# A change to a kernel

A Trainium2 kernel in Tile. Each change is traced through the code before it is run; then its result is given, and at the end why.

## The inputs

From the reference program:

~~~python
D_MODEL = 1024
BATCH = 1
SEQ = 256
DEPTH = 1
GLA_HEADS = 4
GLA_DK = D_MODEL // 2
GLA_DV = D_MODEL
GLA_DKH = GLA_DK // GLA_HEADS
GLA_DVH = GLA_DV // GLA_HEADS
GATE_RANK = 16
GATE_TAU = 16.0
CHUNK = 64
CONV_DIM = D_MODEL
CONV_WIDTH = 3
IN_SIZES = (GLA_DK, GLA_DK, GLA_DV, GATE_RANK, GLA_DV, CONV_DIM, CONV_DIM, CONV_DIM, D_MODEL, D_MODEL)
IN_COLS = sum(IN_SIZES)
IN_SPLITS = tuple(int(s) for s in np.cumsum(IN_SIZES)[:-1])
N_GROUPS = 8
EXPERTS_PER_GROUP = 8
N_EXPERTS = N_GROUPS * EXPERTS_PER_GROUP
TOP_K = 2
D_EXPERT = D_MODEL // 2
MOE_BLOCK = 256
EPS = 1e-6
kernel_name = "hybrid_gla_shortconv_hiermoe_adaln"
_drawn_inputs = setup_inputs
def setup_inputs(seed: int = 0) -> dict:
    key = jax.random.key(seed)
    ks = jax.random.split(key, 24)
    D, L = D_MODEL, DEPTH
    def nrm(k, shape, scale):
        return jax.random.normal(k, shape, jnp.float32) * scale
    return {
        "x": nrm(ks[0], (BATCH, SEQ, D), 1.0),
        "c": nrm(ks[1], (BATCH, D), 1.0),
        "mod_w": nrm(ks[2], (L, D, 6 * D), 0.5 * D ** -0.5),
        "mod_b": nrm(ks[3], (L, 6 * D), 0.02),
        "norm1_g": 1.0 + nrm(ks[4], (L, D), 0.02),
        "w_in": nrm(ks[5], (L, D, IN_COLS), D ** -0.5),
        "gate_w2": nrm(ks[6], (L, GATE_RANK, GLA_DK), GATE_RANK ** -0.5),
        "gate_b": nrm(ks[7], (L, GLA_DK), 0.1),
        "gla_norm_g": 1.0 + nrm(ks[8], (L, GLA_DV), 0.02),
        "conv_w": nrm(ks[9], (L, CONV_WIDTH, CONV_DIM), CONV_WIDTH ** -0.5),
        "w_gla_out": nrm(ks[10], (L, GLA_DV, D), GLA_DV ** -0.5),
        "w_conv_out": nrm(ks[11], (L, CONV_DIM, D), CONV_DIM ** -0.5),
        "w_out": nrm(ks[12], (L, D, D), D ** -0.5),
        "norm2_g": 1.0 + nrm(ks[13], (L, D), 0.02),
        "router_group_w": nrm(ks[14], (L, D, N_GROUPS), D ** -0.5),
        "router_group_b": nrm(ks[15], (L, N_GROUPS), 0.01),
        "router_expert_w": nrm(ks[16], (L, D, N_EXPERTS), D ** -0.5),
        "router_expert_b": nrm(ks[17], (L, N_EXPERTS), 0.01),
        "expert_w1": nrm(ks[18], (L, N_EXPERTS, D, D_EXPERT), D ** -0.5),
        "expert_w3": nrm(ks[19], (L, N_EXPERTS, D, D_EXPERT), D ** -0.5),
        "expert_w2": nrm(ks[20], (L, N_EXPERTS, D_EXPERT, D), D_EXPERT ** -0.5),
        "final_norm_g": 1.0 + nrm(ks[21], (D,), 0.02),
    }
def setup_inputs(seed=0):
    import zlib
    import numpy as np
    out = dict(_drawn_inputs(seed))
    spreads = {}
    factors = {'norm1_g': 5.977,
     'gate_w2': 3.72,
     'gate_b': 8.0,
     'gla_norm_g': 64.0,
     'norm2_g': 24.999,
     'router_group_b': 64.0,
     'router_expert_b': 64.0,
     'final_norm_g': 7.704}
    for name, (base, spread) in spreads.items():
        noise = np.random.default_rng([zlib.crc32(name.encode()), seed]).standard_normal(out[name].shape)
        drawn = base * np.exp(spread * noise) if base else spread * noise
        out[name] = __import__('jax').numpy.asarray(drawn.astype(out[name].dtype))
    for name, factor in factors.items():
        out[name] = (out[name] * factor).astype(out[name].dtype)
    return out
~~~

## The kernel

This version passes the check below. Parts that the changes do not touch are left out, as marked.

~~~python
from contextlib import ExitStack
import concourse.bass as bass
import concourse.tile as tile
from concourse import mybir
from concourse._compat import with_exitstack
F32 = mybir.dt.float32
F32R = mybir.dt.float32r
BF = mybir.dt.bfloat16
I32 = mybir.dt.int32
U32 = mybir.dt.uint32
AF = mybir.ActivationFunctionType
OP = mybir.AluOpType
AX = mybir.AxisListType
D = 1024
KT = 8
TOK = 256
TT = 2
H = 4
NE = 64
CAP = 32
EPG = 4
NGRP = NE // EPG
NU = 12
NOV = 15
EPS = 1e-6
CB, CN1, CN2, CGG, CCW, CGB, NCOL = 0, 48, 56, 64, 72, 96, 100
class Stream:
    def __init__(self, nc, pool, ring, blocks, units):
        self.nc, self.pool, self.ring, self.blocks, self.units = nc, pool, ring, blocks, units
        self.nb, self.at, self.left = 0, {}, [0] * (ring.shape[1] // 4)
        self.tiles, self.tags, self.n = {}, {}, 0
    def bfree(self, i):
        if self.nb < len(self.blocks):
            key, src = self.blocks[self.nb]
            self.nb += 1
            self.at[key] = i
            self.nc.sync.dma_start(self.ring[:, i], src)
            return
        self.left[i // 4] += 1
        if self.left[i // 4] == 4:
            self.free(i // 4)
    def block(self, *key):
        return self.ring[:, self.at[key]]
    def bdone(self, *key):
        self.bfree(self.at.pop(key))
    def slot(self, tag):
        if isinstance(tag, int):
            return self.ring[:, 4 * tag:4 * tag + 4].rearrange("p a b -> p (a b)")
        return self.pool.tile([128, 4096], F32, name="unit", tag=tag)
    def free(self, tag):
        if self.n == len(self.units):
            return
        key, pieces = self.units[self.n]
        self.n += 1
        t = self.slot(tag)
        self.tiles[key], self.tags[key] = t, tag
        for dst, src in pieces:
            self.nc.sync.dma_start(dst(t), src)
    def done(self, key, keep=False):
        tag = self.tags.pop(key)
        del self.tiles[key]
        if not keep:
            self.free(tag)
        return tag
@with_exitstack
def trunk_kernel(ctx: ExitStack, tc: tile.TileContext, xT: bass.AP, c: bass.AP, modw: bass.AP,
                 cols: bass.AP, win: bass.AP, wgd: bass.AP, gw2: bass.AP, wr: bass.AP,
                 rb: bass.AP, fg: bass.AP, ew: bass.AP, out: bass.AP):
    nc = tc.nc
    V, S, T, G = nc.vector, nc.scalar, nc.tensor, nc.gpsimd
    sm = ctx.enter_context(tc.tile_pool(name="sm", bufs=1))
    big = ctx.enter_context(tc.tile_pool(name="big", bufs=1))
    pm = ctx.enter_context(tc.tile_pool(name="pm", bufs=1, space=bass.MemoryType.PSUM))
    pz_cm = tc.tile_pool(name="pz", bufs=1, space=bass.MemoryType.PSUM)
    pz = pz_cm.__enter__()
    ctx.enter_context(tc.manual_schedule())
    rot = {"m": 0, "z": 0}
    mring = [0, 1]
    def mt(*shape):
        i = mring[rot["m"] % len(mring)]
        rot["m"] += 1
        return pm.tile([128, *(shape or (512,))], F32, name="m", tag=f"M{i}")
    def zt(*shape):
        i = rot["z"] % 4
        rot["z"] += 1
        return pz.tile([128, *(shape or (2, TOK))], F32, name="z", tag=f"Z{i}")
    def bcast_rows(ap, n):
        return bass.AP(tensor=ap.tensor, offset=ap.offset, ap=[[0, 128], [1, n]])
    def fl(t):
        return t.rearrange("p a b -> p (a b)")
    worder = ["v0", "v1", "q", "k", "r0", "r1", "c0", "c1", "h0", "h1", "b0", "b1",
              "a0", "a1", "g0", "g1", "A0", "A1", "C0", "C1", "O0", "O1"]
    wpos = {n: i for i, n in enumerate(worder)}
    items = [("vA", "v0", i) for i in range(4)] + [("qA", "q", 0), ("qA", "q", 1)]
    items += [("vB", "v1", i) for i in range(4)] + [("qB", "q", 2), ("qB", "q", 3)]
    for n in worder[3:]:
        items += [(n[0], n, i) for i in range(4)]
    mods = [*range(21, 23), *range(27, 34), *range(46, 64), 64, 65, 66, 67, 68]
    assert len(mods) == 32
    mod_at = {b: (4 + n // 4, n % 4) for n, b in enumerate(mods)}
    blocks = []
    for j in range(len(items) + 3):
        if j < len(items):
            kind, n, i = items[j]
            if kind[0] == "v":
                o = 2 * (kind == "vB")
                blocks += [(("m", o, i), modw[o, :, 1024 * i:1024 * i + 1024]),
                           (("m", o + 1, i), modw[o + 1, :, 1024 * i:1024 * i + 1024])]
            blocks.append((("w", n, i), win[wpos[n], :, 1024 * i:1024 * i + 1024]))
        if j - 3 in mod_at:
            m, i = mod_at[j - 3]
            blocks.append((("m", m, i), modw[m, :, 1024 * i:1024 * i + 1024]))
    units = []
    last = NGRP - 1
    for g in range(NGRP):
        for u in range(NU):
            if g < last or u < KT:
                units.append((("e", g, u), [(lambda t: t, ew[g, u])]))
                continue
            hh, fp = (u - KT) // 2, (u - KT) % 2
            pieces = []
            for i in range(2):
                f = KT + 2 * fp + i
                src = ew[g, f].rearrange("p (j d) -> p j d", j=EPG)[:, :, 512 * hh:512 * hh + 512]
                pieces.append((lambda t, i=i: t[:, 2048 * i:2048 * i + 2048].rearrange("p (j d) -> p j d", j=EPG),
                               src))
            units.append((("e", g, u), pieces))
    ring = big.tile([128, 16, 1024], F32, name="ring", tag="R")
    st = Stream(nc, big, ring, blocks, units)
    def unit(*u):
        return st.tiles[u].rearrange("p (b k) -> p b k", b=4)
    xt = big.tile([128, 4, 1024], F32, name="xt", tag="T5")
    cB, scr = xt[:, 2], xt[:, 3]
    xres = xt[:, 0:2].rearrange("p a (k t) -> p (a k) t", t=TOK)
    for i in range(2):
        nc.sync.dma_start(xres[:, 4 * i:4 * i + 4], xT[:, 4 * i:4 * i + 4])
    nc.sync.dma_start(cB, bcast_rows(c, D))
    colt = sm.tile([128, NCOL], F32, name="colt")
    S.dma_start(colt, cols)
    e11 = big.tile([128, 4096], F32, name="e11", tag="T11")
    smask = e11[:, 0:1024]
    wgt = e11[:, 1024:1280].rearrange("p (k r) -> p k r", k=KT)
    gw2t = e11[:, 1536:2048]
    gdt = e11[:, 2048:2304]
    jp = e11[:, 3072:3200].bitcast(I32)
    gt2 = sm.tile([128, 1024], F32, name="gt")
    wrt = gt2[:, 0:576].rearrange("p (k e) -> p k e", k=KT)
    rbt = gt2[:, 576:648]
    for i in range(16):
        st.bfree(i)
    G.iota(jp, pattern=[[1, 128]], base=0, channel_multiplier=-1)
    onesf = sm.tile([128, 128], F32, name="onesf")
    V.memset(onesf, 1.0)
    epsc = sm.tile([128, 1], F32, name="epsc")
    V.memset(epsc, EPS)
    onec = onesf[:, 0:1]
    ident = sm.tile([128, 128], F32, name="ident")
    V.tensor_scalar(ident, jp, 0.0, None, op0=OP.is_equal)
    cmask = sm.tile([128, 128], I32, name="cmask")
    V.tensor_scalar(cmask, jp, 0.0, None, op0=OP.is_ge)
    V.memset(cmask[0:64, 64:128], 0)
    tri = sm.tile([128, 128], BF, name="tri")
    V.tensor_scalar(tri, jp, 0.0, None, op0=OP.is_gt)
    onesb = sm.tile([128, 128], BF, name="onesb")
    V.memset(onesb, 1.0)
    io = sm.tile([128, 128], F32, name="io")
    G.iota(io, pattern=[[1, 128]], base=0, channel_multiplier=0, allow_small_or_imprecise_dtypes=True)
    iog = sm.tile([128, NGRP + 4], F32, name="iog")
    G.iota(iog, pattern=[[128, NGRP + 4]], base=0, channel_multiplier=0,
           allow_small_or_imprecise_dtypes=True)
    G.memset(smask, 1.0)
    G.memset(smask.rearrange("p (c t) -> p c t", t=64)[:, :, 0:1], 0.0)
    P1 = sm.tile([128, 2, TT, 128], F32, name="P1")
    G.memset(P1, 0.0)
    for h in range(H):
        G.memset(P1[32 * h:32 * h + 1, h // 2, h % 2], 1.0)
    scr2 = sm.tile([128, 256], F32, name="scr2")
    modc = sm.tile([128, 48], F32, name="modc")
    dum = sm.tile([128, 1], F32, name="dum")
    def mod_blk(i, b):
        V.scalar_tensor_tensor(scr, st.block("m", i, b), 1.0, cB, op0=OP.mult, op1=OP.mult,
                               accum_out=modc[:, 4 * i + b:4 * i + b + 1])
        st.bdone("m", i, b)
    def mod_add(i):
        s = slice(4 * i, 4 * i + 4)
        V.tensor_add(modc[:, s], modc[:, s], colt[:, CB + 4 * i:CB + 4 * i + 4])
    tmp = big.tile([128, 2, KT, TOK], F32, name="tmp", tag="T8")
    xnt, hf = tmp[:, 0], tmp[:, 1]
    A1 = sm.tile([128, KT], F32, name="A1")
    hhl = big.tile([128, 2, KT, TOK], F32R, name="hhl", tag="T4")
    hl = (hhl[:, 0], hhl[:, 1])
    b1 = sm.tile([128, KT], F32, name="b1")
    def xnorm(k):
        V.tensor_mul(xnt[:, k], xres[:, k], rstd1)
    def h_mod(k):
        i, b = k // 4, k % 4
        if k > 0:
            mod_blk(2 * i, b)
            mod_blk(2 * i + 1, b)
        S.activation(A1[:, k:k + 1], modc[:, 8 * i + b:8 * i + b + 1], AF.Identity,
                     scale=colt[:, CN1 + k:CN1 + k + 1], bias=b1[:, k:k + 1])
        sh = modc[:, 8 * i + 4 + b:8 * i + 5 + b]
        S.activation(sh, sh, AF.Identity, bias=colt[:, CB + 8 * i + 4 + b:CB + 8 * i + 5 + b])
        S.activation(hf[:, k], xnt[:, k], AF.Identity, scale=A1[:, k:k + 1], bias=sh)
        S.copy(hl[0][:, k], hf[:, k])
    def h_lo(k):
        V.tensor_sub(hl[1][:, k], hf[:, k], hl[0][:, k].bitcast(F32))
    V.tensor_mul(xnt[:, 0:4], xres[:, 0:4], xres[:, 0:4])
    S.activation(xnt[:, 4:8], xres[:, 4:8], AF.Square)
    S.activation(cB, cB, AF.Silu)
    S.activation(dum, epsc, AF.Sqrt)
    for n in (4, 2, 1):
        V.tensor_add(xnt[:, 0:n], xnt[:, 0:n], xnt[:, n:2 * n])
    ps = mt(2, 256)
    for tt in range(TT):
        T.matmul(ps[:, tt, 0:1], xnt[:, 0, 128 * tt:128 * tt + 128], onec, start=True, stop=True)
    rc = sm.tile([128, TT], F32, name="rc")
    S.activation(rc, ps[:, :, 0], AF.Sqrt, bias=epsc, scale=1.0 / D)
    for i in range(2):
        V.tensor_scalar(b1[:, 4 * i:4 * i + 4], colt[:, CB + 8 * i:CB + 8 * i + 4], 1.0, None, op0=OP.add)
    V.tensor_mul(b1, b1, colt[:, CN1:CN1 + 8])
    mod_blk(0, 0)
    V.reciprocal(rc, rc)
    pr1 = mt()
    for tt in range(TT):
        T.transpose(pr1[:, 128 * tt:128 * tt + 128], rc[:, tt:tt + 1].to_broadcast([128, 128]), ident)
    rstd1 = pr1[:, :TOK]
    mod_blk(1, 0)
    xnorm(0)
    P = {}
    for b, (kind, n, i) in enumerate(items):
        P.setdefault(n if kind[0] not in "vq" else kind, b)
    sp = {}
    def split_h(b):
        if b >= len(items):
            return
        kind, n, i = items[b]
        if b % 2 == 0:
            sp[b // 2] = big.tile([128, 2, 2, 1024], F32R, name="sp", tag=f"T{6 + b // 2 % 2}")
        S.copy(sp[b // 2][:, b % 2, 0], st.block("w", n, i))
    def split_l(b):
        if b >= len(items):
            return
        kind, n, i = items[b]
        t = sp[b // 2][:, b % 2]
        V.tensor_sub(t[:, 1], st.block("w", n, i), t[:, 0].bitcast(F32))
        st.bdone("w", n, i)
    PASSES = ((0, 0), (0, 1), (1, 0))
    def mm_blk(b, ps, rhs, k0=0, k1=KT, clear=True):
        t = sp[b // 2][:, b % 2].rearrange("p s (k m) -> p s k m", k=KT)
        for k in range(k0, k1):
            for n, (ws, rs) in enumerate(PASSES):
                T.matmul(ps, t[:, ws, k], rhs[rs][:, k], start=(clear and k == 0 and n == 0),
                         stop=(k == KT - 1 and n == 2), skip_group_check=True)
    def mm_q(b, kind, i, pq):
        t = sp[b // 2][:, b % 2].rearrange("p s (j k m) -> p s j k m", j=2, k=4)
        for j in range(2):
            for k in range(4):
                for n, (ws, rs) in enumerate(PASSES):
                    T.matmul(pq[i % 2][:, j], t[:, ws, j, k], hl[rs][:, k + 4 * (i // 2)],
                             start=(kind == "qA" and j == 0 and k == 0 and n == 0),
                             stop=(kind == "qB" and j == 1 and k == 3 and n == 2), skip_group_check=True)
    def mm_v(b, kk, pv):
        t = sp[b // 2][:, b % 2]
        for tt in range(TT):
            for n, (ws, rs) in enumerate(PASSES):
                for hh in range(2):
                    T.matmul(pv[tt][hh], hl[rs][:, kk, 128 * tt:128 * tt + 128],
                             t[:, ws, 512 * hh:512 * hh + 512],
                             start=(kk == 0 and n == 0), stop=(kk == 7 and n == 2))
    def prep(b):
        kind, n, i = items[b]
        k = 4 * (kind == "vB") + i
        if kind[0] == "v":
            h_mod(k)
        if b > 0:
            split_l(b - 1)
        split_h(b)
        if kind[0] == "v":
            if k < KT - 1:
                xnorm(k + 1)
            h_lo(k)
    def small_loads():
        S.dma_start(wgt, wgd)
        S.dma_start(gw2t, gw2)
    def late_loads():
        S.dma_start(wrt, wr)
        S.dma_start(rbt, bcast_rows(rb, 72))
    L = {}
    ga = big.tile([128, 4, H, TOK], F32, name="ga", tag="T9")
    gb = big.tile([128, 4, H, TOK], F32, name="gb", tag="T10")
    la, bb, eb, enb = (ga[:, i] for i in range(4))
    ekb, qt, kt_, ks = (gb[:, i] for i in range(4))
    decay = sm.tile([128, H, 4], F32, name="decay")
    b4 = bb.rearrange("p h (c t) -> p (h c) t", t=64)
    def gate0():
        ps = mt()
        for k in range(KT):
            j = k % 4
            T.matmul(ps[32 * j:32 * j + 32, :TOK], wgt[:, k], hf[:, k], start=(k < 4), stop=(k >= 4))
        L["pg"] = ps
    def gate0b():
        S.copy(gdt, L["pg"][:, :TOK])
    def gate1(i):
        ps = mt(2, TOK)
        for j in range(2):
            h = 2 * i + j
            T.matmul(ps[:, j], gw2t[:, 128 * h:128 * h + 128], gdt, start=True, stop=True)
        L["pg", i] = ps
    def gate_abs():
        for h in range(H):
            S.activation(bb[:, h], L["pg", h // 2][:, h % 2], AF.Abs, bias=colt[:, CGB + h:CGB + h + 1])
    def gate_min():
        for h in (2, 3, 0, 1):
            V.tensor_scalar(la[:, h], L["pg", h // 2][:, h % 2], colt[:, CGB + h:CGB + h + 1], 0.0,
                            op0=OP.add, op1=OP.min)
    def gate2():
        S.activation(bb, bb, AF.Exp, scale=-1.0)
    def gate3():
        S.activation(bb, bb, AF.Ln, bias=onec)
    def gate4():
        V.tensor_sub(la, la, bb)
        V.tensor_tensor_scan(fl(bb), smask, fl(la), 0.0, op0=OP.mult, op1=OP.add)
    def gate5():
        S.activation(eb, bb, AF.Exp, scale=1.0 / 16)
    def gate6():
        V.tensor_sub(ekb.rearrange("p h (c t) -> p (h c) t", t=64),
                     b4[:, :, 63:64].to_broadcast([128, 16, 64]), b4)
    def gate7():
        V.tensor_copy(decay, eb.rearrange("p h (c t) -> p h c t", t=64)[:, :, :, 63])
    def gate8():
        S.activation(enb, bb, AF.Exp, scale=-1.0 / 16)
        S.activation(ekb, ekb, AF.Exp, scale=1.0 / 16)
    def gla_setup():
        g2 = big.tile([128, 4, 1024], F32, name="gc", tag="T11")
        L["kst"] = g2[:, 0].rearrange("p (t d) -> p t d", t=2)
        L["at"] = g2[:, 1].rearrange("p (t h i) -> p t h i", t=2, h=H)
        for ch, i in ((1, 2), (2, 3), (3, 0)):
            L["S", ch] = g2[:, i].rearrange("p (h d) -> p h d", h=H)
        G.memset(g2[:, 1], 0.0)
    def gla_kst():
        L["pk"] = []
        for tt in range(TT):
            ps = mt(H, 128)
            for h in range(H):
                T.transpose(ps[:, h], ks[:, h, 128 * tt:128 * tt + 128], ident)
            L["pk"].append(ps)
    def gla_kst2():
        for tt in range(TT):
            S.copy(L["kst"][:, tt], fl(L["pk"][tt]))
    def gla_attn():
        L["pa"] = []
        for tt in range(TT):
            s = slice(128 * tt, 128 * tt + 128)
            ps = mt(H, 128)
            for h in range(H):
                T.matmul(ps[:, h], kt_[:, h, s], qt[:, h, s], start=True, stop=True)
            L["pa"].append(ps)
    def gla_attn2(tt):
        V.copy_predicated(L["at"][:, tt], cmask[:, None, :].to_broadcast([128, H, 128]), L["pa"][tt])
    def gla_state(ch):
        tt, r = ch // 2, slice(64 * (ch % 2), 64 * (ch % 2) + 64)
        L["ps"] = []
        for hp in range(2):
            ps = mt(2, 256)
            for j in range(2):
                h = 2 * hp + j
                T.matmul(ps[:, j], L["kst"][r, tt, 128 * h:128 * h + 128],
                         L["v"][r, tt, 256 * h:256 * h + 256], start=True, stop=True)
            L["ps"].append(ps)
    def gla_state2(ch):
        new = L["S", ch + 1]
        for h in range(H):
            if ch == 0:
                S.copy(new[:, h], L["ps"][h // 2][:, h % 2])
            else:
                V.scalar_tensor_tensor(new[:, h], L["S", ch][:, h], decay[:, h, ch:ch + 1],
                                       L["ps"][h // 2][:, h % 2], op0=OP.mult, op1=OP.add)
    def gla_o(h):
        ps = mt(2, TOK)
        vt = L["v"]
        for a in range(2):
            f = 256 * h + 128 * a
            for tt in range(TT):
                s = slice(128 * tt, 128 * tt + 128)
                T.matmul(ps[:, a, s], vt[:, tt, f:f + 128], L["at"][:, tt, h],
                         start=(a == 0 and tt == 0), stop=False, skip_group_check=True)
            for ch in range(1, 4):
                s = slice(64 * ch, 64 * ch + 64)
                T.matmul(ps[:, a, s], L["S", ch][:, h, 128 * a:128 * a + 128], qt[:, h, s],
                         start=False, stop=(a == 1 and ch == 3), skip_group_check=True)
        L["po", h] = ps
    def gla_o2(h):
        S.copy(L["o"][:, 2 * h:2 * h + 2], L["po", h])
        S.activation(L["osq"][:, 2 * h:2 * h + 2], L["po", h], AF.Square)
    def gla_ss():
        ps = mt()
        for a in range(2):
            for h in range(H):
                T.matmul(ps[32 * h:32 * h + 32, :TOK], onesf[:, :32], L["osq"][:, 2 * h + a],
                         start=(a == 0), stop=(a == 1))
        L["pr"] = ps
    def gla_ss2():
        S.activation(scr2, L["pr"][:, :TOK], AF.Sqrt, bias=epsc, scale=1.0 / 256)
    def gla_ss3():
        V.reciprocal(scr2, scr2)
    def gla_ss4():
        L["rso"] = []
        for h in range(H):
            if h % 2 == 0:
                L["rso"].append(mt(2, TOK))
            T.matmul(L["rso"][h // 2][:, h % 2], P1[:, h // 2, h % 2], scr2, start=True, stop=True)
    def o_norm(h):
        oT = L["o"]
        o = oT[:, 2 * h:2 * h + 2]
        V.tensor_mul(o, o, L["rso"][h // 2][:, h % 2:h % 2 + 1].to_broadcast([128, 2, TOK]))
        for k in (2 * h, 2 * h + 1):
            V.scalar_tensor_tensor(oT[:, k], oT[:, k], colt[:, CGG + k:CGG + k + 1], L["sr"][:, k],
                                   op0=OP.mult, op1=OP.mult)
    def put_h(dst, x, s):
        S.copy(dst[:, 0, s], x)
    def put_l(dst, x, s):
        V.tensor_sub(dst[:, 1, s], x, dst[:, 0, s].bitcast(F32))
    def o_split(h, f):
        if f is put_h and h == 0:
            L["ohl"] = big.tile([128, 2, KT, TOK], F32R, name="ohl", tag="T10")
        f(L["ohl"], L["o"][:, 2 * h:2 * h + 2], slice(2 * h, 2 * h + 2))
    def conv_tap0(s):
        for k in range(s.start, s.stop):
            S.activation(L["cu"][:, 1, k], L["cu"][:, 0, k], AF.Identity, scale=colt[:, CCW + 16 + k:CCW + 17 + k])
    def conv_taps(s):
        for k in range(s.start, s.stop):
            u, t = L["cu"][:, 0, k], L["cu"][:, 1, k]
            for j in (1, 0):
                d = 2 - j
                V.scalar_tensor_tensor(t[:, d:], u[:, :TOK - d], colt[:, CCW + 8 * j + k:CCW + 8 * j + k + 1],
                                       t[:, d:], op0=OP.mult, op1=OP.add)
    todo = {}
    def at(i, f, *a):
        todo.setdefault(i, []).append((f, a))
    def pre(i, f, *a):
        todo.setdefault((i, "pre"), []).append((f, a))
    at(1, small_loads)
    at(10, late_loads)
    at(10, gate0)
    pre(11, gate0b)
    at(12, gate1, 0)
    at(12, gate1, 1)
    pre(13, gate_abs)
    pre(14, gate2)
    at(13, gate_min)
    pre(15, gate3)
    at(16, gate4)
    at(17, gate5)
    at(17, gate6)
    pre(18, gate7)
    pre(18, gate8)
    at(19, lambda: k_evac(0))
    at(20, lambda: q_evac())
    at(20, lambda: k_evac(1))
    at(20, gla_setup)
    at(21, gla_kst)
    pre(22, gla_kst2)
    at(22, gla_attn)
    pre(23, gla_attn2, 0)
    pre(24, gla_attn2, 1)
    at(24, gla_state, 0)
    pre(25, gla_state2, 0)
    at(25, gla_state, 1)
    pre(26, gla_state2, 1)
    at(26, gla_state, 2)
    pre(27, gla_state2, 2)
    at(29, gla_o, 0)
    at(29, gla_o, 1)
    pre(30, gla_o2, 0)
    pre(30, gla_o2, 1)
    at(30, gla_o, 2)
    at(30, gla_o, 3)
    pre(31, gla_o2, 2)
    pre(31, gla_o2, 3)
    at(33, gla_ss)
    pre(34, gla_ss2)
    at(35, gla_ss3)
    at(37, gla_ss4)
    for h in range(H):
        at(39 + 2 * h, o_norm, h)
        at(42 + 2 * h, o_split, h, put_h)
        at(43 + 2 * h, o_split, h, put_l)
    for b, (m, i) in mod_at.items():
        at(b, mod_blk, m, i)
        if i == 3:
            at(b, mod_add, m)
    A2 = sm.tile([128, KT], F32, name="A2")
    B2 = modc[:, 24:32]
    rconst = sm.tile([128, 72], F32, name="rconst")
    ssq = sm.tile([128, TT, 4], F32, name="ssq")
    r8 = xt[:, 2:4].rearrange("p a b -> p (a b)")
    def pre_router():
        V.scalar_tensor_tensor(A2, modc[:, 32:40], 1.0, colt[:, CN2:CN2 + 8], op0=OP.add, op1=OP.mult)
        ps = mt()
        for k in range(KT):
            T.matmul(ps[:, :72], B2[:, k:k + 1].to_broadcast([128, 128]), wrt[:, k],
                     start=(k == 0), stop=(k == KT - 1))
        V.tensor_add(rconst, ps[:, :72], rbt)
        V.tensor_mul(wrt, wrt, A2[:, :, None].to_broadcast([128, KT, 72]))
        S.activation(dum, epsc, AF.Sqrt)
    at(74, pre_router)
    def x1_stats(q):
        pt = mt(TT, 2, 128)
        for j in range(2):
            for tt in range(TT):
                s = slice(128 * tt, 128 * tt + 128)
                k = 2 * q + j
                T.matmul(L["pl"][:, tt, :72], xres[:, k, s], wrt[:, k], start=(k == 0 and tt == 0),
                         stop=(k == 7), skip_group_check=True)
                T.transpose(pt[:, tt, j], xres[:, k, s], ident)
        for tt in range(TT):
            S.activation(scr2, fl(pt[:, tt]), AF.Square, accum_out=ssq[:, tt, q:q + 1])
        acc4 = L["acc"].rearrange("p t (q d) -> p t q d", q=4)
        S.copy(acc4[:, :, q], pt.rearrange("p t j d -> p t (j d)"))
    pv = [[zt(512) for _ in range(2)] for _ in range(TT)]
    pq = [pm.tile([128, 2, TOK], F32, name="m", tag=f"M{2 + i}") for i in range(2)]
    ps = None
    def conv_setup():
        L["cu"] = big.tile([128, 2, KT, TOK], F32, name="cu", tag="T11")
    def c_evac(s, ps):
        S.copy(L["cu"][:, 0, s], ps)
    def q_evac():
        for j in range(2):
            V.scalar_tensor_tensor(qt[:, 2 * j:2 * j + 2], pq[j], 128.0 ** -0.5, eb[:, 2 * j:2 * j + 2],
                                   op0=OP.mult, op1=OP.mult)
        mring[:] = [0, 1, 2, 3]
        rot["m"] = 0
    def k_evac(j):
        s = slice(2 * j, 2 * j + 2)
        V.tensor_mul(ks[:, s], L["pk", j], ekb[:, s])
        V.tensor_mul(kt_[:, s], L["pk", j], enb[:, s])
    def b_evac(q, ps):
        if q == 0:
            L["chl"] = big.tile([128, 2, KT, TOK], F32R, name="chl", tag="T9")
        x = L["cu"][:, 1, 2 * q:2 * q + 2]
        V.tensor_mul(x, x, ps)
    def b_high(q):
        s = slice(2 * q, 2 * q + 2)
        put_h(L["chl"], L["cu"][:, 1, s], s)
    def b_low(q):
        s = slice(2 * q, 2 * q + 2)
        put_l(L["chl"], L["cu"][:, 1, s], s)
        if q == 3:
            st.free("T11")
    def r_evac(q, ps):
        if q == 0:
            t = big.tile([128, 2, KT, TOK], F32, name="so", tag="T9")
            L["sr"], L["osq"] = t[:, 0], t[:, 1]
        S.activation(L["sr"][:, 2 * q:2 * q + 2], ps, AF.Silu)
    def evac(b, kind, n, i, ps):
        half = int(n[1:] or 0)
        q = 2 * half + i // 2
        s = slice(2 * q, 2 * q + 2)
        if kind == "vB" and i == 3:
            t = big.tile([128, 2, 2048], F32, name="vo", tag="T8")
            L["v"] = t[:, 0].rearrange("p (t d) -> p t d", t=2)
            L["o"] = t[:, 1].rearrange("p (k t) -> p k t", k=KT)
            for tt in range(TT):
                for hh in range(2):
                    (V.tensor_copy if tt else S.copy)(L["v"][:, tt, 512 * hh:512 * hh + 512], pv[tt][hh])
        if i % 2 == 0:
            return
        if kind == "k":
            L["pk", q] = ps
        elif kind == "r":
            pre(b + 5, r_evac, q, ps)
        elif kind == "c":
            if q == 0:
                pre(b + 4, conv_setup)
            pre(b + 4, c_evac, s, ps)
        elif kind == "h":
            V.tensor_mul(L["cu"][:, 0, s], L["cu"][:, 0, s], ps)
            at(b + 1, conv_tap0, s)
            at(b + 2, conv_taps, s)
        elif kind == "b":
            pre(b + 4, b_evac, q, ps)
            at(b + 5, b_high, q)
            at(b + 6, b_low, q)
        elif kind in "ag":
            if kind == "a" and q == 0:
                L["sg"] = big.tile([128, 2, KT, TOK], F32, name="sg", tag="T8")
            S.activation(L["sg"][:, 0 if kind == "a" else 1, s], ps, AF.Sigmoid)
        elif kind == "A":
            V.tensor_mul(L["sg"][:, 0, s], L["sg"][:, 0, s], ps)
            if q == 3:
                st.free("T10")
        elif kind == "C":
            if q == 0:
                L["yhl"] = big.tile([128, 2, KT, TOK], F32R, name="yhl", tag="T4")
            y, t = L["sg"][:, 0, s], L["sg"][:, 1, s]
            V.tensor_mul(t, t, ps)
            V.tensor_add(y, y, t)
            put_h(L["yhl"], y, s)
            if q < 3:
                at(b + 1, put_l, L["yhl"], y, s)
            else:
                put_l(L["yhl"], y, s)
                at(b + 2, o_setup)
        elif kind == "O":
            for k in range(2 * q, 2 * q + 2):
                V.scalar_tensor_tensor(xres[:, k], ps[:, k % 2], modc[:, 16 + k:17 + k], xres[:, k],
                                       op0=OP.mult, op1=OP.add)
            at(b + 1, x1_stats, q)
    def o_setup():
        st.free("T9")
        wk = big.tile([128, 2, TT, D], F32, name="wk", tag="T8")
        L["acc"], L["h2"] = wk[:, 0], wk[:, 1]
        L["pl"] = mt(2, 128)
        mring.remove((rot["m"] - 1) % 4)
        rot["m"] = 0
    def run(b):
        for f, a in todo.pop(b, []):
            f(*a)
    pend = None
    nb = len(items)
    for b in range(3):
        prep(b)
    for b, (kind, n, i) in enumerate(items):
        if i % 2 == 0 and kind[0] not in "vq":
            ps = zt()
        early = items[min(b + 3, nb - 1)][0][0] in "vq"
        if b + 2 < nb and items[b + 2][1] == "q" and not early:
            split_l(b + 2)
        if early:
            prep(b + 3)
        else:
            split_h(b + 3)
        if pend:
            evac(b, *pend)
        run((b, "pre"))
        if not early:
            split_l(b + 3)
        run(b)
        if kind[0] == "v":
            mm_v(b, 4 * (kind == "vB") + i, pv)
        elif kind[0] == "q":
            mm_q(b, kind, i, pq)
        else:
            rhs = {"A": "ohl", "C": "chl", "O": "yhl"}.get(kind)
            rhs = hl if rhs is None else (L[rhs][:, 0], L[rhs][:, 1])
            if n == "O0" and i == 0:
                mm_blk(b, ps[:, 0], rhs, 0, 6)
                mm_blk(b + 1, ps[:, 1], rhs, 0, 6, clear=False)
                mm_blk(b, ps[:, 0], rhs, 6, 8)
            elif n == "O0" and i == 1:
                mm_blk(b, ps[:, 1], rhs, 6, 8)
            else:
                mm_blk(b, ps[:, i % 2], rhs)
        pend = (kind, n, i, ps)
    for t in ("T6", "T7", "T4"):
        st.free(t)
    run(nb)
    evac(nb, *pend)
    run(nb + 1)
    acc, h2 = L["acc"], L["h2"]
    assert not todo
    rs = sm.tile([128, 4], F32, name="rs")
    pl = L["pl"]
    V.tensor_reduce(rs[:, 2:4], ssq, axis=AX.X, op=OP.add)
    S.activation(rs[:, 0:2], rs[:, 2:4], AF.Sqrt, bias=epsc, scale=1.0 / D)
    V.reciprocal(rs[:, 0:2], rs[:, 0:2])
    o = [0]
    def scratch(*shape):
        n = 1
        for d in shape:
            n *= d
        t = r8[:, o[0]:o[0] + n]
        o[0] += n
        assert o[0] <= 2048
        if len(shape) == 2:
            t = t.rearrange("p (a b) -> p a b", a=shape[0])
        return t
    lg = scratch(2, 72)
    gm, gi = scratch(2, 8), scratch(2, 8).bitcast(U32)
    oh8, el = scratch(2, 8), scratch(2, 8)
    em, ei = scratch(2, 8), scratch(2, 8).bitcast(U32)
    gif, eid = scratch(2), scratch(2, 2)
    OO = scratch(4, 64).rearrange("p (t k) e -> p t k e", t=2)
    O1, O2 = OO[:, :, 0], OO[:, :, 1]
    prr = scratch(4, 64).rearrange("p (t k) e -> p t k e", t=2)
    pr = prr.rearrange("p t k e -> p (t k e)")[:, 0:128].rearrange("p (t e) -> p t e", t=2)
    big8 = scratch(2, 2)
    nm, ex, zz, pw = scratch(2, 2), scratch(2, 8), scratch(2, 2), scratch(2, 2)
# ... lines 690 to 692 left out
    osum = sm.tile([128, 2, 64], BF, name="osum")
    rank = sm.tile([128, 2, 2], F32, name="rank")
    dst = sm.tile([128, 2, 2], F32, name="dst")
    dov = sm.tile([128, 2, 2], F32, name="dov")
    wt = sm.tile([128, 2, 2], F32, name="wt")
    dg = sm.tile([128, 4, NGRP], F32, name="dg")
    dgo = sm.tile([128, 4, 4], F32, name="dgo")
    ebi = sm.tile([128, 3, 16], I32, name="ebi")
    for tt in range(TT):
        V.scalar_tensor_tensor(lg[:, tt], pl[:, tt, :72], rs[:, tt:tt + 1], rconst, op0=OP.mult, op1=OP.add)
    for tt in range(TT):
# ... lines 704 to 706 left out
    for tt in range(TT):
# ... lines 708 to 713 left out
    for tt in range(TT):
# ... lines 715 to 721 left out
    V.tensor_scalar(dst, eid, float(CAP), None, op0=OP.mult)
# ... lines 723 to 727 left out
    T.matmul(pc[:, 2], onesb, osum[:, 1], start=False, stop=True)
    S.copy(cnt, pc[:, 2])
    V.tensor_mul(prr, pc[:, 0:2, None, :].to_broadcast([128, 2, 2, 64]), OO)
    V.tensor_reduce(rank, prr, axis=AX.X, op=OP.add)
    V.tensor_scalar(big8, rank, float(CAP), 8192.0, op0=OP.is_ge, op1=OP.mult)
# ... lines 733 to 737 left out
    pa = ctx.enter_context(tc.tile_pool(name="pa", bufs=2, space=bass.MemoryType.PSUM))
# ... lines 739 to 743 left out
        for tt in range(TT):
# ... lines 745 to 748 left out
        for tt in range(TT):
# ... lines 750 to 752 left out
        for tt in range(TT):
            V.tensor_scalar(wt[:, tt], pw[:, tt], rs[:, 2 + tt:3 + tt], zz[:, tt, 0:1], op0=OP.mult, op1=OP.mult)
    def overflow_tables():
        V.tensor_scalar(xb, cnt, float(CAP), None, op0=OP.is_gt)
# ... lines 757 to 764 left out
        V.scalar_tensor_tensor(dov, ovs, float(CAP), rank, op0=OP.mult, op1=OP.add)
        V.tensor_scalar(big8, rank, float(CAP), 8192.0, op0=OP.is_lt, op1=OP.mult)
# ... lines 767 to 774 left out
        V.tensor_reduce(ef, cmp, axis=AX.X, op=OP.add)
        V.tensor_scalar(ebi[:, 0, :NOV], ef, float(NE - 1), None, op0=OP.min)
        V.tensor_scalar(ebi[:, 1, :NOV], ebi[:, 0, :NOV], 2, None, op0=OP.arith_shift_right)
        V.tensor_scalar(ebi[:, 2, :NOV], ebi[:, 0, :NOV], 3, None, op0=OP.bitwise_and)
        V.tensor_copy(ebi[:, 0, 15:16], incl[:, 63:64])
    Pm = sm.tile([128, TT, 128], F32, name="Pm")
    gt, gT = gt2[:, 0:512], gt2[:, 512:1024].rearrange("p (f s) -> p f s", f=4)
    X = {}
    def slots(key, d, i):
        for k in range(2):
            for tt in range(TT):
                V.tensor_scalar(P1[:, k, tt], io, d[:, 2 * tt + k, i:i + 1], None, op0=OP.is_equal)
        V.tensor_add(Pm, P1[:, 0], P1[:, 1])
    def gather(key, i):
        xg = X["xg"][i % 2]
        for hh in range(2):
            ps = mt(4, 128)
            for k in range(4):
                for tt in range(TT):
                    f = 512 * hh + 128 * k
                    T.matmul(ps[:, k], h2[:, tt, f:f + 128], Pm[:, tt], start=(tt == 0), stop=(tt == 1))
            for k in range(4):
                kk = 4 * hh + k
                if k % 2 == 0:
                    S.activation(xg[:, kk], ps[:, k], AF.Identity, bias=B2[:, kk:kk + 1], scale=A2[:, kk:kk + 1])
                else:
                    V.tensor_scalar(xg[:, kk], ps[:, k], A2[:, kk:kk + 1], B2[:, kk:kk + 1],
                                    op0=OP.mult, op1=OP.add)
        X[key] = xg
    def slot_weights(key):
        for tt in range(TT):
            V.tensor_scalar(P1[:, 1, tt], P1[:, 1, tt], wt[:, tt, 1:2], None, op0=OP.mult)
            V.scalar_tensor_tensor(P1[:, 0, tt], P1[:, 0, tt], wt[:, tt, 0:1], P1[:, 1, tt],
                                   op0=OP.mult, op1=OP.add)
        ps = mt(TT, 128)
        for tt in range(TT):
            T.transpose(ps[:, tt], P1[:, 0, tt], ident)
        pwt = sm.tile([128, TT, 128], F32, name="pwt", bufs=2)
        S.copy(pwt, ps)
        X["w", key] = pwt
    def tile_mm(ps, lhsT, w, first, last):
        for hh in range(2):
            for j in range(EPG):
                T.matmul(ps[32 * j:32 * j + 32, 512 * hh:512 * hh + 512], lhsT[:, 32 * j:32 * j + 32],
                         w[:, j, 512 * hh:512 * hh + 512], start=first, stop=last)
    def l1_unit(ps, key, u, w):
        tile_mm(ps, X[key][:, u], w, u == 0, u == KT - 1)
    def act(ps):
        S.activation(gt, ps[:, 0:512], AF.Silu)
        V.tensor_mul(gt, gt, ps[:, 512:1024])
        p = mt(4, 128)
        for f in range(4):
            T.transpose(p[:, f], gt[:, 128 * f:128 * f + 128], ident)
        S.copy(gT, p)
    def l2_unit(ps, f, w):
        tile_mm(ps, gT[:, f], w, f == 0, f == 3)
    def evac_y(ps, hs=(0, 1)):
        s = slice(512 * hs[0], 512 * hs[-1] + 512)
        V.tensor_mul(X["y"][:, s], ps[:, s], X["g2r"][:, s])
    def combine(key, hs=(0, 1)):
        pwt = X["w", key]
        for hh in hs:
            for tt in range(TT):
                s = slice(512 * hh, 512 * hh + 512)
                ps = mt()
                T.matmul(ps, pwt[:, tt], X["y"][:, s], start=True, stop=True)
                V.tensor_add(acc[:, tt, s], acc[:, tt, s], ps)
# ... lines 842 to 845 left out
    def after_start():
        weights()
        overflow_tables()
        S.activation(dum, epsc, AF.Silu)
    def after_start2():
        slot_weights(0)
        for hh in range(2):
            p = mt(4, 128)
            for k in range(4):
                cc = 40 + 4 * hh + k
                T.transpose(p[:, k], modc[:, cc:cc + 1].to_broadcast([128, 128]), ident)
            S.copy(X["g2r"][:, 512 * hh:512 * hh + 512], fl(p))
    def overflow(tag):
        n = nc.values_load(ebi[0:1, 0, 15:16], min_val=0, max_val=NOV)
        rows = ew.rearrange("g u p (j d) -> (g u p) j d", j=EPG)
        with tc.If(n > 0):
            for og in range(4):
                with tc.If(n > 4 * og):
                    nb = min(4, NOV - 4 * og)
                    regs = []
                    for j in range(nb):
                        b = 4 * og + j
                        regs.append((nc.sync.value_load(ebi[0:1, 1, b:b + 1], min_val=0, max_val=NGRP - 1),
                                     nc.sync.value_load(ebi[0:1, 2, b:b + 1], min_val=0, max_val=EPG - 1)))
                    def load(u):
                        t = st.slot(tag).rearrange("p (j d) -> p j d", j=EPG)
                        for j in range(EPG):
                            hi, lo = regs[min(j, nb - 1)]
                            nc.sync.dma_start(t[:, j:j + 1], rows[bass.ds(hi * (NU * 128) + u * 128, 128),
                                                                 bass.ds(lo, 1)])
                        return t
                    slots("o", dgo, og)
                    gather("o", 0)
                    slot_weights("o")
                    ps = pa.tile([128, D], F32, name="a")
# ... lines 881 to 883 left out
                    ps = pa.tile([128, D], F32, name="a")
# ... lines 885 to 888 left out
    OVG = NGRP - 3
    fgr = h2[:, 0]
    sq = h2[:, 1]
    for g in range(NGRP):
        if g == OVG:
            combine(g - 1)
            held = st.done(("e", g - 1, NU - 1), keep=True)
            overflow(held)
            slots(g, dg, g)
            gather(g, g)
            slot_weights(g)
            st.free(held)
        ps = pa.tile([128, D], F32, name="a")
        for u in range(KT):
            l1_unit(ps, g, u, unit("e", g, u))
            st.done(("e", g, u))
            if g == 0 and u == 0:
                after_start()
            if g == 0 and u == 3:
                after_start2()
            if u == 2 and g > 0 and g != OVG:
                combine(g - 1)
            if u == 4 and g + 1 < NGRP and g + 1 != OVG:
                slots(g + 1, dg, g + 1)
                gather(g + 1, g + 1)
# ... lines 914 to 917 left out
        ps = pa.tile([128, D], F32, name="a")
        if g < last:
            for f in range(4):
                l2_unit(ps, f, unit("e", g, KT + f))
                if not (g + 1 == OVG and f == 3):
                    st.done(("e", g, KT + f))
            evac_y(ps)
    S.activation(dum, epsc, AF.Sqrt)
    for hh in range(2):
        for fp in range(2):
            w = st.tiles["e", last, KT + 2 * hh + fp].rearrange("p (i j d) -> p i j d", i=2, j=EPG)
            for i in range(2):
                f = 2 * fp + i
                for j in range(EPG):
                    T.matmul(ps[32 * j:32 * j + 32, 512 * hh:512 * hh + 512], gT[:, f, 32 * j:32 * j + 32],
                             w[:, i, j], start=(f == 0), stop=(f == 3))
            if hh == 1 and fp == 0:
                combine(last, (0,))
                for tt in range(TT):
                    S.activation(sq[:, 0:512], acc[:, tt, 0:512], AF.Square, accum_out=ssq[:, tt, 0:1])
        evac_y(ps, (hh,))
    combine(last, (1,))
    for tt in range(TT):
# ... lines 941 to 946 left out
_INS = ["xT", "c", "modw", "cols", "win", "wgd", "gw2", "wr", "rb", "fg", "ew"]
def layouts(inp):
    import numpy as np
    a = {k: np.asarray(v) for k, v in inp.items()}
    def col(v):
        return v.reshape(-1, 128).T
    def fm(w):
        return w.reshape(KT, 128, 4, 128).transpose(1, 2, 0, 3).reshape(128, 4096)
    units = [(1, 0), (0, 0), (1, 1), (0, 1)] + [(ch, i) for ch in (2, 3, 4, 5) for i in range(2)]
    mw = a["mod_w"][0].reshape(D, 6, 2, 4, 128).transpose(1, 2, 4, 3, 0)
# ... lines 957 to 975 left out
    return {
# ... lines 977 to 980 left out
        "gw2": np.tile(np.pad(a["gate_w2"][0], ((0, 16), (0, 0))), (4, 1)),
# ... lines 982 to 985 left out
def kernel(**inputs):
# ... lines 987 to 991 left out
    for name, a in layouts(inputs).items():
        a = np.ascontiguousarray(a)
        arrays[f"in_{name}_dram"] = a
        args[name] = nc.dram_tensor(f"in_{name}_dram", a.shape, mybir.dt.from_np(a.dtype), kind="ExternalInput").ap()
    res = nc.dram_tensor("out_0_dram", (TOK, D), F32, kind="ExternalOutput").ap()
    with tile.TileContext(nc) as tc:
        trunk_kernel(tc, out=res, **args)
    r = run_bass_kernel_spmd(nc, [arrays], core_ids=[0])
    return r.results[0]["out_0_dram"].reshape(1, TOK, D)
~~~

## The check

Each version is built for the chip and then run in the instruction-level simulator with its race detector on. The run must end, and the outputs must be finite and agree with the reference within bounds. A version can fail by a data race, a semaphore race, a deadlock, NaN or inf, wrong values, a read of memory that it has not written, or a refusal by the build. The simulator fills memory that was never written with NaN and refuses most reads of bytes that still belong to an earlier tile. Tile gives a tile its slot at its first write; tiles of one tag take their slots in the order in which the code first writes them, while other ready work may be reordered; a deadlock over slots is found when the kernel is built. The race detector takes semaphore waits and drains, with what follows from them, as order. Queue order serves between TensorE's matmuls and transposes, except in the row-tile case below; on another engine it does not order a compute instruction's write after an earlier compute instruction's read, whatever the distance. It also counts as data races, when nothing orders them, two engines on one PSUM bank and 32-partition quadrant, reads included; two matmuls from different row tiles of one tiling mode into one bank and quadrant; and two Pool instructions in which different Q7 cores both read or both write the same 16 partitions, the cores being counted from each operand's start partition. A wait on an engine's compute instruction covers its earlier compute instructions. Most reads of SBUF or PSUM bytes last written under another tensor's name are refused, padding included.

## Change 1, to the kernel above

~~~diff
--- before.py
+++ after.py
@@ -22,6 +22,9 @@
 NGRP = NE // EPG
 NU = 12
 NOV = 15
+NB = 12
+LA = 5
+SPLIT = ("T6", "T7", "T3")
 EPS = 1e-6
 CB, CN1, CN2, CGG, CCW, CGB, NCOL = 0, 48, 56, 64, 72, 96, 100
 class Stream:
@@ -99,7 +102,7 @@
     assert len(mods) == 32
     mod_at = {b: (4 + n // 4, n % 4) for n, b in enumerate(mods)}
     blocks = []
-    for j in range(len(items) + 3):
+    for j in range(len(items) + LA):
         if j < len(items):
             kind, n, i = items[j]
             if kind[0] == "v":
@@ -107,8 +110,8 @@
                 blocks += [(("m", o, i), modw[o, :, 1024 * i:1024 * i + 1024]),
                            (("m", o + 1, i), modw[o + 1, :, 1024 * i:1024 * i + 1024])]
             blocks.append((("w", n, i), win[wpos[n], :, 1024 * i:1024 * i + 1024]))
-        if j - 3 in mod_at:
-            m, i = mod_at[j - 3]
+        if j - LA in mod_at:
+            m, i = mod_at[j - LA]
             blocks.append((("m", m, i), modw[m, :, 1024 * i:1024 * i + 1024]))
     units = []
     last = NGRP - 1
@@ -125,7 +128,7 @@
                 pieces.append((lambda t, i=i: t[:, 2048 * i:2048 * i + 2048].rearrange("p (j d) -> p j d", j=EPG),
                                src))
             units.append((("e", g, u), pieces))
-    ring = big.tile([128, 16, 1024], F32, name="ring", tag="R")
+    ring = big.tile([128, NB, 1024], F32, name="ring", tag="R")
     st = Stream(nc, big, ring, blocks, units)
     def unit(*u):
         return st.tiles[u].rearrange("p (b k) -> p b k", b=4)
@@ -146,7 +149,7 @@
     gt2 = sm.tile([128, 1024], F32, name="gt")
     wrt = gt2[:, 0:576].rearrange("p (k e) -> p k e", k=KT)
     rbt = gt2[:, 576:648]
-    for i in range(16):
+    for i in range(NB):
         st.bfree(i)
     G.iota(jp, pattern=[[1, 128]], base=0, channel_multiplier=-1)
     onesf = sm.tile([128, 128], F32, name="onesf")
@@ -236,7 +239,7 @@
             return
         kind, n, i = items[b]
         if b % 2 == 0:
-            sp[b // 2] = big.tile([128, 2, 2, 1024], F32R, name="sp", tag=f"T{6 + b // 2 % 2}")
+            sp[b // 2] = big.tile([128, 2, 2, 1024], F32R, name="sp", tag=SPLIT[b // 2 % len(SPLIT)])
         S.copy(sp[b // 2][:, b % 2, 0], st.block("w", n, i))
     def split_l(b):
         if b >= len(items):
@@ -444,17 +447,18 @@
     at(10, late_loads)
     at(10, gate0)
     pre(11, gate0b)
-    at(12, gate1, 0)
-    at(12, gate1, 1)
-    pre(13, gate_abs)
-    pre(14, gate2)
-    at(13, gate_min)
-    pre(15, gate3)
-    at(16, gate4)
-    at(17, gate5)
-    at(17, gate6)
-    pre(18, gate7)
+    pre(11, lambda: v_evac())
+    at(11, gate1, 0)
+    at(11, gate1, 1)
+    pre(12, gate_abs)
+    at(12, gate_min)
+    pre(13, gate2)
+    pre(14, gate3)
+    at(15, gate4)
+    at(16, gate6)
+    pre(17, gate5)
     pre(18, gate8)
+    at(18, gate7)
     at(19, lambda: k_evac(0))
     at(20, lambda: q_evac())
     at(20, lambda: k_evac(1))
@@ -548,6 +552,13 @@
         put_l(L["chl"], L["cu"][:, 1, s], s)
         if q == 3:
             st.free("T11")
+    def v_evac():
+        t = big.tile([128, 2, 2048], F32, name="vo", tag="T8")
+        L["v"] = t[:, 0].rearrange("p (t d) -> p t d", t=2)
+        L["o"] = t[:, 1].rearrange("p (k t) -> p k t", k=KT)
+        for hh in range(2):
+            for tt in range(TT):
+                (V.tensor_copy if tt else S.copy)(L["v"][:, tt, 512 * hh:512 * hh + 512], pv[tt][hh])
     def r_evac(q, ps):
         if q == 0:
             t = big.tile([128, 2, KT, TOK], F32, name="so", tag="T9")
@@ -557,13 +568,6 @@
         half = int(n[1:] or 0)
         q = 2 * half + i // 2
         s = slice(2 * q, 2 * q + 2)
-        if kind == "vB" and i == 3:
-            t = big.tile([128, 2, 2048], F32, name="vo", tag="T8")
-            L["v"] = t[:, 0].rearrange("p (t d) -> p t d", t=2)
-            L["o"] = t[:, 1].rearrange("p (k t) -> p k t", k=KT)
-            for tt in range(TT):
-                for hh in range(2):
-                    (V.tensor_copy if tt else S.copy)(L["v"][:, tt, 512 * hh:512 * hh + 512], pv[tt][hh])
         if i % 2 == 0:
             return
         if kind == "k":
@@ -619,23 +623,24 @@
             f(*a)
     pend = None
     nb = len(items)
-    for b in range(3):
+    for b in range(LA):
         prep(b)
     for b, (kind, n, i) in enumerate(items):
         if i % 2 == 0 and kind[0] not in "vq":
             ps = zt()
-        early = items[min(b + 3, nb - 1)][0][0] in "vq"
-        if b + 2 < nb and items[b + 2][1] == "q" and not early:
-            split_l(b + 2)
+        nxt = b + LA
+        early = nxt < nb and items[nxt][0][0] in "vq"
         if early:
-            prep(b + 3)
+            prep(nxt)
         else:
-            split_h(b + 3)
+            if items[min(nxt, nb) - 1][1] == "q":
+                split_l(nxt - 1)
+            split_h(nxt)
         if pend:
             evac(b, *pend)
         run((b, "pre"))
         if not early:
-            split_l(b + 3)
+            split_l(nxt)
         run(b)
         if kind[0] == "v":
             mm_v(b, 4 * (kind == "vB") + i, pv)
@@ -653,7 +658,7 @@
             else:
                 mm_blk(b, ps[:, i % 2], rhs)
         pend = (kind, n, i, ps)
-    for t in ("T6", "T7", "T4"):
+    for t in (*SPLIT, "T4"):
         st.free(t)
     run(nb)
     evac(nb, *pend)
~~~

### Trace

1. Hunks in order.
- Constants: `NB = 12`, `LA = 5`, `SPLIT = ("T6", "T7", "T3")`; T3 is a new tag of pool `big`.
- `blocks`: late mod blocks are queued after weight item `b + 5` instead of `b + 3`.
- `ring`: 12 slots of 1024 fp32 instead of 16; `left` has 3 entries; 12 priming `bfree` calls.
- `split_h`: `sp` rotates over three tags.
- Schedule: gate steps move; `v_evac` is called at `pre(11)`.
- `v_evac`: the `vo` tile (T8) and four copies out of `pv` (Z0 to Z3), taken out of `evac`, loop order swapped.
- Main loop: lookahead 5; the extra `split_l` for q.
- Tail: frees T6, T7, T3, T4.

2. Items. 0–3 vA, 4–5 qA, 6–9 vB, 10–11 qB, 12–15 k, 16–23 r, 24–31 c, 32–39 h, 40–47 b, 48–55 a, 56–63 g, 64–71 A, 72–79 C, 80–87 O; `nb = 88`. Blocks: 88 weights, 16 early mods and 32 late mods.

3. SBUF. The ring loses 4 × 4096 = 16384 bytes per partition; T3 adds 2·2·1024·4 = 16384, and the later `unit` tile is 4096·4 = 16384. The total is unchanged.

4. Are ring keys present when looked up? `st.block` needs the key in `at`. Order: indices 0–2 are m00, m10, w0; 3–5, 6–8 and 9–11 items 1–3; 12 is w4; 13 w5; 14–16 item 6; up to 25 for item 9; 26 w10; 27 w11. Each `bdone` loads one more. After `mod_blk(0,0)` and `mod_blk(1,0)` 14 are loaded. `prep(1)` frees three (17), `prep(2)` 20, `prep(3)` 23, `prep(4)` 24, `prep(5)` 25, `prep(6)` needs 14–16 and reaches 28. The loaded count stays 12 ahead of the consumed count. Later, iteration b takes `w(b+5)` then mod b, which is the list order at `j = b + 5`. The last mod, b = 68, sits at j = 73. No key is missing.

5. Is every `split_l` called once? `prep(1)` to `prep(4)` cover 0–3; iterations 0–6 run `prep(5)` to `prep(11)` and cover 4–10. Iteration 7: `nxt = 12`, not early, `items[11][1] == "q"`, so `split_l(11)`, `split_h(12)`, `split_l(12)`. Iteration 8 tests `items[12]`, a k item. From iteration 83 `min(nxt, nb) - 1 = 87` and both splits return early. Each item is split once.

6. Can an `sp` slot wait on matmuls emitted later? Tiles 0, 1, 2 take T6, T7, T3. Tile 3 (item 6, T6) is first written in iteration 1, before `mm_v(1)`, which reads tile 0. Is that a cycle? The writer is `S.copy` in `split_h(6)`; `mm_v(1)` needs `h_lo(1)` and `split_l(1)`, both from the prologue, so nothing it needs stands behind that copy. The passing code has the same shape: with lookahead 3 and two tags, `split_h(4)` is emitted in iteration 1 on tile 0's tag. The general case: in odd iteration b the copy waits for matmuls b−1 and b. Inputs of matmul b on ScalarE must precede that copy or come from earlier iterations.
- `mm_v(9)` needs `hl[.][:, 7]`, written in `prep(9)`, iteration 4.
- The first users of new Z slots are even iterations; an odd b needs b−1 finished, whose slot was released by work emitted no later than iteration b−1. Z0 for iteration 12 is released by `v_evac` in iteration 11.
- TensorE work in `run(b)` ahead of matmul b on an odd b is the sensitive part; step 7 takes it.

7. Iteration 11. Emission order: `split_h(16)` on ScalarE (tile 8, tag `SPLIT[2]` = T3), `evac` (returns), `gate0b` on ScalarE, `v_evac`, `split_l(16)`, `gate1(0)`, `gate1(1)` on TensorE, then `mm_q(11)`. Tile 8 replaces tile 5 on T3, which holds items 10 and 11. So `S.copy(sp[8]...)` needs `mm_q(11)` to have read tile 5. `mm_q(11)` is emitted after `gate1`, whose `T.matmul(ps[:, j], gw2t[...], gdt, ...)` reads `gdt`. `gdt` is written by `S.copy(gdt, L["pg"][:, :TOK])`, emitted on ScalarE after `split_h(16)`. In emission order this closes: `split_h(16)` → release of tile 5 → `mm_q(11)` → behind `gate1` on TensorE → `gate0b` → behind `split_h(16)` on ScalarE. The Trainium skill, "PSUM — Partial Sum Buffer", states that the ScalarE queue is strict FIFO and that matmuls start and complete in program order, so these queues cannot untie it.

8. Does the passing version contain such a chain, which would show reordering resolves it? There `gate0b` is in iteration 11, `gate1` in iteration 12, where `split_h(15)` opens no tile; the move of `gate1` to 11 is what puts producer and consumer in one odd iteration. Other odd iterations, unchanged by the diff: 21 `gla_kst` reads `ks` from `k_evac(1)` in iteration 20. In 25, `pre(25, gla_state2, 0)` is four ScalarE copies out of two M tiles, then `gla_state(1)` takes two new `mt` tiles. After `q_evac` the ring is M0–M3: `gla_kst` 0,1; `gla_attn` 2,3; `gla_state(0)` 0,1; `gla_state(1)` 2,3, released by VectorE `gla_attn2` in 23 and 24. No same-iteration ScalarE dependence. In 29, `gla_o(0..1)` take M2, M3, released by VectorE in 26, and read states from 27 or earlier. In 33, `gla_ss` reads `osq` from 31. In 37, `scr2` comes from 35. In 81–87, `x1_stats(q)` runs at b+1 for evac at even b, and reads `xres` written in the earlier iteration. The passing schedule avoids this pattern on every odd iteration printed, which fits `tc.manual_schedule()` keeping emission order per engine. How that mode treats a blocked instruction is not printed; if `gate0b` could be hoisted above the blocked copy, or `mm_q(11)` above `gate1`, the cycle would open.

9. `v_evac` at `pre(11)`. `vo` on T8 needs `tmp` released; its last reader is `gate0` reading `hf` in iteration 10, before the cycle. ScalarE reads Z0, Z1 and VectorE Z2, Z3, separate tiles, so no shared bank. `L["v"]` is first read at 24 and `L["o"]` first written at 30.

10. Gate order. `gate1(0)` takes M0, where `pg` of `gate0` follows `ps` (M0) and `pr1` (M1): `pg` is M0, then `gate1` M1 and M0; M0 is released by `gate0b`, a second link into the cycle. `gate6` (16) reads `bb` from `gate4` (15); `gate7` (18) reads `eb` from `gate5` (17); `gate8` reads `ekb` from 16; `k_evac(0)` at 19 follows. The data order holds.

11. Tail. Ring slot groups 0–2 plus T11, T10, T9, T6, T7, T3, T4 give ten unit slots, against 4 + 6 = 10 before. Every ring slot is freed once after the blocks run out, so each `left` entry reaches 4.

12. Partly left out: gla_o, kernel, layouts, overflow, overflow_tables, weights; the finding does not rest on them.

13. Weighing. Space, keys, splits and data order close. The one fault found is the iteration-11 cycle over slot T3 through `split_h(16)`, `gate0b`, `gate1` and `mm_q(11)`. It is met at build, ahead of any value check, and holds whenever emission order is kept per engine. The forecast is a deadlock; a pass remains possible only if ready work is reordered around the blocked copy.

Verdict before the run: it deadlocks (chance of passing: 24 in 100).

### Result

The version deadlocked.

~~~text
DeadlockException: Deadlock detected!
Tile gc_762 (needed by I-763, InstMemset from kernel.py::343) is waiting for a slot of tag 'T11' of pool 'big' (bufs=1); all of that tag's slots are held by e11_76.
Tile sp_471 (needed by I-472, InstTensorCopy from kernel.py::243) is waiting for a slot of tag 'T3' of pool 'big' (bufs=1); all of that tag's slots are held by sp_343.
If the tiles on a line above must be live at the same time, raise bufs= for their tag or give some of them another tag.
  line 1002, in kernel: with tile.TileContext(nc) as tc:
~~~

## Trying a fix

Step 7 found it: `sp_471` is tile 8, written by `split_h(16)` on T3, and `sp_343` is tile 5, awaiting `mm_q(11)`. `gc_762` is the follow-on: `e11_76` keeps T11 while `gate1` and `gate4` are stuck. `gate0b` must precede that copy on ScalarE, which also keeps `gate1` in 11.

~~~diff
--- before.py
+++ after.py
@@ -447,5 +447,5 @@
     at(10, late_loads)
     at(10, gate0)
-    pre(11, gate0b)
+    at(10, gate0b)
     pre(11, lambda: v_evac())
     at(11, gate1, 0)
~~~

`gate0b` now stands after `gate0` in iteration 10 and before `split_h(16)` on ScalarE. Its inputs come from matmuls already emitted, so `gate1` finds `gdt` written and M0 free, and `mm_q(11)` can release tile 5. No space or tile count changes. The other odd iterations show no ScalarE result needed by the same iteration's matmuls. The remaining risk is a second fault in the smaller ring or the gate order. Chance of passing: 87 in 100.

The patched version passed the check.

The run confirms the order argument in the simulator; the patched version was not run on a chip. The patch cures the fault and drops no overlap: `split_h(16)` waits for `mm_q(11)`, which follows `gate0` anyway. "`gate0b` must precede that copy" is too strong: `gate1` behind `mm_q(11)` also breaks the cycle. No other printed place needs mending. The smaller ring and the other gate moves were not tested alone.

## Why change 1 failed

The rule comes from the message: a new tile waits until the holder of its tag's only slot is released, so until the last use of the held tile has run. The Trainium skill, "PSUM — Partial Sum Buffer", adds that ScalarE's queue is strict FIFO and that matmuls run in program order.

Before the change the same kind of slot wait stood in iteration 11, at `split_h(14)`, but `at(12, gate1, 0)` put `gate1` behind `mm_q(11)`.

On a chip. The build stops while the instructions are being ordered, so no program exists and nothing reaches a chip.

The trace in hindsight. The forecast was right. Step 7 decided it.

Step 10 says "`gate1(0)` takes M0"; it takes M1, and `gate1(1)` takes M0. That wait for `gate0b` remains in the patched version and is harmless, since `gate0b` now waits only for work emitted before it.

Step 8 says "In 81–87, `x1_stats(q)` runs"; it runs at 83, 85, 87 and in `run(nb + 1)`, which is 89. Step 12 lists `gla_o` as partly left out, but it is printed whole.

Steps 8 and 13 left open whether ready work could pass a blocked copy. The deadlock settles that neither `gate0b` nor `mm_q(11)` was moved around the block. The patched version keeps the ring, the lookahead, the three `sp` tags and `v_evac`, and its pass supports steps 3, 4, 5, 6, 9 and 11 in the simulator.

To carry over. When a step or a lookahead changes in a manually ordered schedule, find each write that opens a new tile in a slot before the last use of the old tile there is emitted. Check that neither that use nor anything ahead of it on its engine needs, directly or through waits on other engines, the opening write or an instruction queued behind it.
